# Transformer layer: attention, gated linear recurrence, conv-gated feed-forward with Winograd products

A Trainium2 kernel in Tile, and a series of changes to it. Each change is traced through the code, then its result is given.

The kernel normalises the input, runs causal attention and a chunked gated recurrence, projects both with a residual into `h_`, and then applies a normalised feed-forward block with a convolution gate. The operands of the weight products are split into a high and a low F32R part, and each such product is three matmuls. `Ring` streams weight blocks in the order of `plan` through five `raw` tiles into five `whi`/`wlo` slots, or into the tiles that `aside` gives for a few keys, and `done` releases a block after its last product. For `f` of 2 and above, `up` forms gate and value halves from seven Winograd products, four of them over the sums `T[1]` to `T[4]`, and `down` adds the down projection into `h_` with DVE. PE keeps the order of the code under `manual_schedule`; the other engines are ordered by tracked dependencies and by the slots of each tag.

## The inputs

The reference program's inputs, by name, type and shape:

~~~text
x: float32 [1, 1024, 1024]
norm1_g: float32 [1, 1024]
w_in: float32 [1, 1024, 3584]
attn_norm_g: float32 [1, 512]
hgrn_norm_g: float32 [1, 512]
hgrn_lb_logits: float32 [2, 512]
w_out: float32 [1, 1024, 1024]
norm2_g: float32 [1, 1024]
w_up: float32 [1, 1024, 5632]
conv_w: float32 [1, 3, 2816]
conv_b: float32 [1, 2816]
w_down: float32 [1, 2816, 1024]
final_norm_g: float32 [1024]
~~~

## The kernel

This version passes the check below. Parts that the changes do not touch are left out, as marked.

~~~python
import math
from contextlib import ExitStack
import concourse.bass as bass
import concourse.tile as tile
from concourse import mybir
from concourse._compat import with_exitstack
from concourse.masks import make_identity
F32 = mybir.dt.float32
F32R = mybir.dt.float32r
I32 = mybir.dt.int32
AF = mybir.ActivationFunctionType
ALU = mybir.AluOpType
PSUM = bass.MemoryType.PSUM
P = 128
SEQ = 1024
DM = 1024
NCT = DM // P
H2 = 512
NH = 8
DH = 64
NG = 4
NFF = 22
EPS = 1e-6
KS = 4
BIG = 1e30
V_G1 = 0
V_AG = 8
V_HG = 12
V_LB = 16
V_G2 = 24
V_CW = 32
V_CB = V_CW + 3 * NFF
V_GF = V_CB + NFF
V_N = V_GF + 8
def f32(ap):
    return ap.bitcast(F32)
class Ring:
    RAWS, DEPTH = 5, 5
    def __init__(self, nc, pool, plan):
        self.nc, self.pool = nc, pool
        self.plan, self.at, self.live, self.n = list(plan), 0, {}, 0
        self.raws = 0
        self.aside = {}
    def raw(self, src=None):
        t = self.pool.tile([P, H2], F32, tag="raw", name=f"raw{self.raws}", bufs=self.RAWS)
        self.raws += 1
        if src is not None:
            t = t[:, : src.shape[-1]]
            self.nc.sync.dma_start(t, src)
        return t
    def fill(self, count=99):
        while count and self.at < len(self.plan):
# ... lines 53 to 63 left out
            else:
                self.n += 1
                hi = self.pool.tile([P, H2], F32R, tag="whi", name=f"whi{i}", bufs=self.DEPTH)
                lo = self.pool.tile([P, H2], F32R, tag="wlo", name=f"wlo{i}", bufs=self.DEPTH)
# ... lines 68 to 70 left out
    def get(self, key):
        return self.live[key]
    def done(self, key):
        del self.live[key]
        self.n -= key not in self.aside
        self.fill()
class Mix:
    def __init__(self, nc, w):
        self.nc, self.w = nc, w
    def part(self, i):
        return self.w[:, H2 * i : H2 * (i + 1)]
    def a11(self, ring):
        self.g0, self.v0, self.v1 = (ring.raw(self.part(i)) for i in range(3))
        return self.g0
    def s1(self, ring):
        self.s = ring.raw()
        self.nc.vector.tensor_add(self.s, self.v0, self.v1)
        self.nc.vector.tensor_sub(self.v0, self.g0, self.v0)
        return self.s
    def s2(self, ring):
        self.nc.vector.tensor_sub(self.s, self.s, self.g0)
        return self.s
    def a12(self, ring):
        self.g1 = ring.raw(self.part(3))
        return self.g1
    def s3(self, ring):
        return self.v0
    def s4(self, ring):
        self.nc.vector.tensor_sub(self.s, self.g1, self.s)
        return self.s
    def a22(self, ring):
        return self.v1
class Fill:
    def __init__(self):
        self.q, self.credit = [], 0.0
    def add(self, *gens):
        self.q += gens
    def run(self, us=1e9):
        self.credit += us
        while self.q and self.credit > 0:
            c = next(self.q[0], None)
            if c is None:
                self.q.pop(0)
            else:
                self.credit -= c
        if us > 1e6:
            self.credit = 0.0
@with_exitstack
def hybrid_kernel(ctx: ExitStack, tc: tile.TileContext, xT, w_qk, w_tok, w_hg, w_out, w_up,
                  w_down, vecs, amask, hmask, out):
    nc = tc.nc
    PE, DVE, ACT, POOL = nc.tensor, nc.vector, nc.scalar, nc.gpsimd
    ctx.enter_context(tc.manual_schedule(engines={mybir.EngineType.PE}))
    def pool(name, side, **kw):
        return tc.tile_pool(name=name, bufs=1, side=side, reuse_waits="tile", **kw)
    cpool = ctx.enter_context(pool("const", "left"))
    ringp = ctx.enter_context(pool("ring", "left"))
    ACT.preload_act_table_set("natural_log_exp_and_others")
    vec = cpool.tile([P, V_N], F32, name="vec")
    ident = cpool.tile([P, P], F32, name="ident")
    ones = cpool.tile([P, P], F32, name="ones")
    lb = cpool.tile([P, 2 * NG], F32, name="lb")
    epst = cpool.tile([P, 1], F32, name="epst")
    R1T = cpool.tile([P, 8], F32, name="R1T")
    DVE.memset(epst, EPS)
    DVE.memset(ones, 1.0)
    make_identity(nc, ident)
    halves = [slice(0, H2), slice(H2, SEQ)]
    plan = []
    def want(key, src):
        plan.append(((key, 0), src[:, 0:H2]))
        plan.append(((key, 1), src[:, H2 : 2 * H2]))
    def want_tok(key, g):
        for i in range(4):
            plan.append(((key, i), w_tok[g, i // 2, :, (i % 2) * H2 : (i % 2 + 1) * H2]))
    def want_hg(kind, h):
        want((kind, h), w_hg[4 * {"hq": 0, "hf": 1, "hg": 2}[kind] + h])
# ... lines 148 to 168 left out
    for hf in range(2):
        for d in range(0, NCT, 2):
            for part in range(2):
                for e in (d, d + 1):
                    plan.append(((("out", hf, e), part), w_out[e, :, part * H2 : (part + 1) * H2]))
    def want_down(fs):
        for i in range(2):
            for f in fs:
                plan.append(((("dn", f), i), w_down[f, :, i * H2 : (i + 1) * H2]))
    def part(f, i):
        return w_up[f, :, H2 * i : H2 * (i + 1)]
    for f in range(NFF):
        if f < 2:
            plan += [((x, f), part(f, i)) for x, i in (("a11", 0), ("a12", 3), ("a21", 1), ("a22", 2))]
        else:
            m = Mix(nc, w_up[f])
            plan += [((x, f), getattr(m, x)) for x in ("a11", "a12", "s1", "s2", "s4", "s3", "a22")]
        if f == 1 or (f > 2 and f % 2 == 0):
            want_down((f // 2 * 2 - 2, f // 2 * 2 - 1) if f > 1 else (0, 1))
    want_down((NFF - 2, NFF - 1))
    ring = Ring(nc, ringp, plan)
    def col(j):
        return vec[:, j : j + 1]
    def rstd(y, ms, t, ss, inv):
        ACT.activation(t, ss, AF.Ln, bias=epst, scale=inv)
        ACT.activation(y, t, AF.Exp, scale=-0.5)
        DVE.tensor_scalar(ms, ss, inv, EPS, op0=ALU.mult, op1=ALU.add)
        DVE.tensor_mul(t, y, y)
        DVE.scalar_tensor_tensor(ms, t, -0.5, ms, op0=ALU.mult, op1=ALU.mult)
        DVE.scalar_tensor_tensor(y, ms, 1.5, y, op0=ALU.add, op1=ALU.mult)
        return y
    rv_cm = pool("rv", "right")
    rv = rv_cm.__enter__()
    def rtile(name, dt=F32):
        return rv.tile([P, H2], dt, tag="r", name=name, bufs=8)
    def vtile(shape, dt, name):
        return rv.tile(shape, dt, tag="v", name=name, bufs=2)
    u_cm = pool("u", "left")
    up_ = u_cm.__enter__()
    uhi = up_.tile([P, NCT, SEQ], F32R, name="uhi")
    ulo = up_.tile([P, NCT, SEQ], F32R, name="ulo")
    R1 = up_.tile([P, SEQ], F32, name="R1")
    ps1_cm = pool("ps1", "left", space=PSUM)
    ps1 = ps1_cm.__enter__()
    def bank(tag, name):
        return ps1.tile([P, H2], F32, tag=tag, name=name, bufs=2)
    at_cm = pool("at", "right")
    at = at_cm.__enter__()
    TB = 3
    def aside(i):
        return tuple(at.tile([P, H2], F32R, tag=x, name=f"{x}w{i}", bufs=TB) for x in ("th", "tl"))
    ring.aside = {(("qk", 1), i): aside for i in range(2)}
    ring.aside["a12", 1] = None
    nc.sync.dma_start(vec, vecs)
    xts = {}
    for hf in range(2):
        xts[hf] = vtile([P, NCT, H2], F32, f"xt{hf}")
        for c in range(NCT):
            nc.sync.dma_start(xts[hf][:, c], xT[c, :, halves[hf]])
            if hf == 0 and c in (0, 3):
                ring.fill(2)
    ring.fill()
    sums = {}
    def scale_x(hf, c):
        t = halves[hf]
        x = xts[hf][:, c]
        ACT.mul(uhi[:, c, t], x, col(V_G1 + c))
        DVE.scalar_tensor_tensor(ulo[:, c, t], x, col(V_G1 + c), f32(uhi[:, c, t]), op0=ALU.mult, op1=ALU.subtract)
    def square_x(hf, c):
        x = xts[hf][:, c]
        if c == 0:
            sums[hf] = rtile(f"sums{hf}")
            ACT.activation(sums[hf], x, AF.Square)
        else:
            sq = rtile(f"sq{hf}_{c}")
            ACT.activation(sq, x, AF.Square)
            (POOL if c in (2, 4) else DVE).tensor_add(sums[hf], sums[hf], sq)
    def rms1(hf):
        ss = bank("t", f"ss{hf}")
        PE.matmul(ss, ones, sums[hf], start=True, stop=True)
        st = bank("t", f"sst{hf}")
        for i in range(4):
            PE.matmul(st[:, i : i + 1], sums[hf][:, i * P : (i + 1) * P], ones[:, 0:1], start=True, stop=True)
        rstd(R1[:, halves[hf]], rtile(f"ms{hf}"), rtile(f"rt{hf}"), ss, 1.0 / DM)
        tm = cpool.tile([P, 8], F32, name=f"rst{hf}")
        rstd(R1T[:, 4 * hf : 4 * hf + 4], tm[:, 0:4], tm[:, 4:8], st[:, 0:4], 1.0 / DM)
    for c in range(NCT):
        scale_x(0, c)
    for c in range(NCT):
        square_x(0, c)
    def dense(key, hf, evac, last, tag="mm"):
        t = halves[hf]
        ps = bank(tag, f"p{key}{hf}".translate({ord(x): "_" for x in "(', )"}))
        for c in range(NCT):
            hi, lo = ring.get((key, c // 4))
            s = slice((c % 4) * P, (c % 4 + 1) * P)
            PE.matmul(ps, hi[:, s], uhi[:, c, t], start=(c == 0), stop=False)
            PE.matmul(ps, hi[:, s], ulo[:, c, t], start=False, stop=False)
            PE.matmul(ps, lo[:, s], uhi[:, c, t], start=False, stop=(c == NCT - 1))
            if last and c % 4 == 3:
                ring.done((key, c // 4))
            yield 0.65
        evac(ps)
    def tok(key, t, evac, last):
        ps = bank("mm", f"p{key}_{t}")
        tk = slice(t * P, (t + 1) * P)
        for c in range(NCT):
            hi, lo = ring.get((key, c // 2))
            s = slice((c % 2) * 256, (c % 2 + 1) * 256)
            PE.matmul(ps[:, :256], uhi[:, c, tk], hi[:, s], start=(c == 0), stop=False)
            PE.matmul(ps[:, :256], uhi[:, c, tk], lo[:, s], start=False, stop=False)
            PE.matmul(ps[:, :256], ulo[:, c, tk], hi[:, s], start=False, stop=(c == NCT - 1))
            if last and c % 2 == 1:
                ring.done((key, c // 2))
            yield 0.33
        evac(t, ps)
    def two(kind, i, evac):
        key = f"{kind}_{i}"
        for e in range(2):
            o = bank("mm", f"p{key}_{e}")[:, :256]
            tk = slice((2 * i + e) * P, (2 * i + e + 1) * P)
            for c in range(NCT):
                hi, lo = ring.get((key, c // 2))
                s = slice((c % 2) * 256, (c % 2 + 1) * 256)
                PE.matmul(o, uhi[:, c, tk], hi[:, s], start=(c == 0), stop=False)
# ... lines 294 to 303 left out
    if True:
        mask = at.tile([P, SEQ], F32, name="mask")
        nc.sync.dma_start(mask, amask)
        NQ = 2
        kls = []
        for i in range(NQ):
            kl = at.tile([P, SEQ], F32R, name=f"kl{i}")
# ... lines 311 to 313 left out
        def qk_half(h, hf, last, tag="mm"):
            t = halves[hf]
            def evac(ps):
                if hf == 0:
                    qk[h] = (at.tile([P, SEQ], F32R, tag="qs", name=f"qs{h}", bufs=NQ),
                             at.tile([P, SEQ], F32R, tag="kh", name=f"kh{h}", bufs=NQ), kls[h % NQ])
                qs, kh, kl = qk[h]
                x = at.tile([P, H2], F32, tag="x", name=f"x{h}_{hf}")
# ... lines 322 to 329 left out
        def qk_block(h):
            return [qk_half(h, 0, False), qk_half(h, 1, True)]
        def v_evac(g):
            def evac(t, ps):
                if g not in vs:
                    vs[g] = vtile([P, 8, 4, P], F32R, f"v{g}")
                dst = vs[g][:, t]
                src = ps[:, :256].rearrange("p (h e) -> p h e", h=4)
                ACT.mul(dst[:, :, 0:64], src, R1T[:, t : t + 1])
                DVE.scalar_tensor_tensor(dst[:, :, 64:128], src, R1T[:, t : t + 1], f32(dst[:, :, 0:64]),
                                         op0=ALU.mult, op1=ALU.subtract)
            return evac
        def score_steps(h, j):
            Ps = []
            qs, kh, kl = qk[h]
            for i in range(2):
                qb = 2 * j + i
                n = (qb + 1) * P
                Pt = at.tile([P, (5 + i + 2 * (j % 2)) * P], F32, tag=f"P{j % 2}{i}", name=f"P{h}_{qb}")
                st = at.tile([P, 4], F32, tag="st", name=f"st{h}_{qb}", bufs=6)
                Ps.append(Pt)
                for k0 in range(0, n, H2):
                    w = min(n, k0 + H2) - k0
                    S = bank("s", f"S{h}_{qb}_{k0}")
# ... lines 354 to 369 left out
        def value_steps(h, j, Ps):
            A, B = Ps
            O = bank("o", f"O{h}_{j}")
            V = vs[h // 4]
            parts = {}
            def tr(i):
                T = bank("t", f"T{h}_{j}_{i}")
# ... lines 377 to 387 left out
                th = at.tile([P, H2], F32R, tag="th", name=f"th{h}_{j}_{i}", bufs=TB)
                tl = at.tile([P, H2], F32R, tag="tl", name=f"tl{h}_{j}_{i}", bufs=TB)
# ... lines 390 to 392 left out
            def pv(i):
                th, tl = parts.pop(i)
                last = i == j
                v0, v1 = V[:, 2 * i, h % 4, :], V[:, 2 * i + 1, h % 4, :]
                PE.matmul(O[:, 0:256], v0, th[:, 0:256], start=(i == 0), stop=False)
                PE.matmul(O[:, 0:256], v0, tl[:, 0:256], start=False, stop=False)
                o_, m_ = (O[:, 0:256], slice(256, 512)) if not last else (O[:, 128:256], slice(256, 384))
                PE.matmul(o_, v1, th[:, m_], start=False, stop=False)
                PE.matmul(o_, v1, tl[:, m_], start=False, stop=last)
            def end():
                ot = at.tile([64, 256], F32, tag="ot", name=f"ot{h}_{j}", bufs=2)
                ACT.copy(ot, O[64:128, 0:256])
                r0 = 64 * (h % 2)
                DVE.tensor_add(raw[h // 2, j // 2][r0 : r0 + 64, (j % 2) * 256 : (j % 2 + 1) * 256], O[0:64, 0:256], ot)
# ... lines 407 to 413 left out
        def late_pv():
            pv, i, end = pending.pop(0)
            pv(i)
            if end:
                end()
        def iv_evac(g):
            def evac(t, ps):
                nonlocal iv
                if iv is None:
                    iv = vtile([P, 8, 512], F32, "iv")
                ACT.mul(iv[:, t, 256 * g : 256 * (g + 1)], ps[:, :256], R1T[:, t : t + 1])
            return evac
# ... lines 426 to 492 left out
    attn_lo = mix.tile([P, 4, SEQ], F32R, name="attn_lo")
    rec_hi0 = mix.tile([P, 4, H2], F32R, name="rec_hi0")
    def gtile(name, dt=F32):
        return mix.tile([P, H2], dt, tag="g", name=name, bufs=4)
# ... lines 497 to 499 left out
    with pool("hg", "right") as hg:
        hm = hg.tile([P, P], I32, name="hm")
        nc.sync.dma_start(hm, hmask)
        def ht(tag, nm, bufs=1):
            return hg.tile([P, H2], F32, tag=tag, name=nm, bufs=bufs)
        def sigmoid(dst, src):
            ACT.activation(dst, src, AF.Exp, scale=-1.0)
            ACT.activation(dst, dst, AF.Ln, bias=1.0)
            ACT.activation(dst, dst, AF.Exp, scale=-1.0)
        gate = {}
        def f_half(h, hf, last):
            def evac(ps):
                nm = f"{h}_{hf}"
                A, B = ht("A", "A" + nm, 2), ht("B", "B" + nm, 2)
                DVE.tensor_mul(A, ps, R1[:, halves[hf]])
                DVE.tensor_scalar_max(A, A, -40.0)
                sigmoid(A, A)
                DVE.tensor_scalar(A, A, lb[:, NG + h : NG + h + 1], lb[:, h : h + 1], op0=ALU.mult, op1=ALU.add)
                DVE.tensor_scalar(B, A, -1.0, 1.0, op0=ALU.mult, op1=ALU.add)
                ACT.activation(A, A, AF.Ln)
                gate[h, hf] = [A, B]
            return dense(("hf", h), hf, evac, last)
        def q_half(h, hf, last):
            def evac(ps):
                nm = f"{h}_{hf}"
                E, F = ht("E", "E" + nm, 2), ht("F", "F" + nm)
                DVE.tensor_mul(E, ps, R1[:, halves[hf]])
                DVE.tensor_scalar_max(F, E, -40.0)
                sigmoid(F, F)
                POOL.tensor_mul(E, E, F)
                gate[h, hf].append(E)
            return dense(("hq", h), hf, evac, last)
        G = {}
        def g_half(h, hf, last):
            def evac(ps):
                nm = f"{h}_{hf}"
                g_, F = gtile("G" + nm) if h < 2 else rtile("G" + nm), ht("F", "Fg" + nm)
                DVE.tensor_mul(g_, ps, R1[:, halves[hf]])
                DVE.tensor_scalar_max(F, g_, -40.0)
                sigmoid(F, F)
                POOL.tensor_mul(g_, g_, F)
                G[h, hf] = g_
            return dense(("hg", h), hf, evac, last)
        def attn_norm(hf):
# ... lines 544 to 553 left out
            R = rstd(ht("rs_y", f"ray{hf}"), ht("rs_m", f"ram{hf}"), ht("F", f"rat{hf}"), ss, 1.0 / 512)
# ... lines 555 to 564 left out
        tm = hg.tile([P, NG], F32, name="lb_m")
        e01 = hg.tile([P, 2 * NG], F32, name="lb_e")
# ... lines 567 to 574 left out
        AT = hg.tile([P, 4, P], F32, name="AT")
        POOL.memset(AT, 0.0)
        state = {}
        def recur(h, hf):
            A, B, E = gate.pop((h, hf))
            nm = f"{h}_{hf}"
            C = ht("C", "C" + nm)
# ... lines 582 to 585 left out
            sm = hg.tile([P, 12], F32, tag="sm", name=f"sm{nm}", bufs=2)
# ... lines 587 to 589 left out
            ex = hg.tile([P, 12], F32, tag="ex", name=f"ex{nm}", bufs=2)
# ... lines 591 to 618 left out
            U = ht("rs_m", f"U{nm}").rearrange("p (c t) -> p c t", c=4)
# ... lines 620 to 627 left out
            if hf == 0:
                state[h] = hg.tile([P, P], F32, tag="carry", name=f"carry{h}", bufs=2)
                POOL.tensor_copy(state[h], U[:, 3])
            yield
            psO = bank("o", f"psO{nm}")
            for c in range(4):
                s = slice(c * P, (c + 1) * P)
                no_state = hf == 0 and c == 0
                PE.matmul(psO[:, s], iv[:, 4 * hf + c, h * P : (h + 1) * P], AT[:, c], start=True, stop=no_state)
                if not no_state:
# ... lines 638 to 640 left out
            yield
            ss = bank("t", f"hss{nm}")
            PE.matmul(ss, ones, sq, start=True, stop=True)
            R = rstd(ht("rs_y", f"rhy{nm}"), ht("rs_m", f"rhm{nm}"), ht("kT", f"rht{nm}"), ss, 1.0 / P)
            r = ht("kT", f"rr{nm}")
            DVE.scalar_tensor_tensor(r, psO, col(V_HG + h), R, op0=ALU.mult, op1=ALU.mult)
            g_ = G[h, hf]
            POOL.tensor_mul(g_, r, g_)
            yield
        def split_rec(hf):
            if hf == 1:
                rec_hi[1] = vtile([P, 4, H2], F32R, "rec_hi1")
            for h in range(NG):
                g_ = G.pop((h, hf))
                rec_lo[h, hf] = (gtile if hf else rtile)(f"rl{h}_{hf}", F32R)
                ACT.copy(rec_hi[hf][:, h], g_)
                DVE.tensor_sub(rec_lo[h, hf], g_, f32(rec_hi[hf][:, h]))
        def weave(chain, us, n, other=None, skip=0):
            for i, _ in enumerate(chain):
                fill.run(us / n)
                if other and i >= skip:
                    next(other, None)
            fill.run()
# ... lines 664 to 667 left out
        for h in range(NG):
            fill.add(g_half(h, 0, False), g_half(h, 1, True))
            weave(recur(h, 0), 10.4, 5, norms[h - 1] if h in (1, 2) else None, 2)
            if h + 1 < NG:
                fill.add(f_half(h + 1, 0, False), q_half(h + 1, 0, False))
                weave(recur(h, 1), 10.4, 5)
                fill.add(f_half(h + 1, 1, True), q_half(h + 1, 1, True))
                if h < 2:
# ... lines 676 to 680 left out
        u_cm.__exit__(None, None, None)
        hp_cm = pool("hres", "left")
        hp = hp_cm.__enter__()
        h_ = hp.tile([P, NCT, SEQ], F32, name="h")
        op_cm = pool("op", "left")
        op = op_cm.__enter__()
        def otile(tag, name, bufs):
            return op.tile([P, H2], F32, tag=tag, name=name, bufs=bufs)
        accs = {}
        def out_pair(hf, d0):
            t = halves[hf]
            ps, xr = {}, {}
            for part in range(2):
                for d in (d0, d0 + 1):
                    key = ("out", hf, d)
                    if part == 0:
                        xr[d] = otile("g", f"xr{hf}_{d}", 2)
                        nc.sync.dma_start(xr[d], xT[d, :, t])
                        ps[d] = bank("mm", f"po{hf}_{d}")
                    hi, lo = ring.get((key, part))
                    for c in range(4):
                        s = slice(c * P, (c + 1) * P)
                        if part == 0:
                            mhi, mlo = attn_hi[:, c, t], attn_lo[:, c, t]
                        else:
                            mhi, mlo = rec_hi[hf][:, c], rec_lo[c, hf]
                        PE.matmul(ps[d], hi[:, s], mhi, start=(part == 0 and c == 0), stop=False)
                        PE.matmul(ps[d], hi[:, s], mlo, start=False, stop=False)
                        PE.matmul(ps[d], lo[:, s], mhi, start=False, stop=(part == 1 and c == 3))
                        if c == 3:
                            ring.done((key, part))
                        yield 0.65
                    if part == 1:
                        DVE.tensor_add(h_[:, d, t], ps[d], xr[d])
                        sq = None if d == 0 else otile("w", f"sq2_{hf}_{d}", 1)
                        if d == 0:
                            accs[hf] = otile("q", f"acc{hf}", 1)
                            ACT.activation(accs[hf], h_[:, d, t], AF.Square)
                        else:
                            ACT.activation(sq, h_[:, d, t], AF.Square)
                            if d < NCT - 1:
                                POOL.tensor_add(accs[hf], accs[hf], sq)
                            else:
                                accs[hf, 1] = sq
        split_rec(0)
        fill.add(*[out_pair(0, d) for d in range(0, NCT, 2)])
        weave(recur(NG - 1, 1), 41.5, 5)
        split_rec(1)
    u2_cm = [pool(f"u2{hf}", "left") for hf in range(2)]
    u2 = [None, None]
    def norm2(hf):
        t = halves[hf]
        ss = bank("t", f"ss2_{hf}")
        PE.matmul(ss, ones, accs[hf], start=True, stop=False)
        PE.matmul(ss, ones, accs[hf, 1], start=False, stop=True)
        yield
        if hf:
            ms, y, tt = otile("cv", "r2m_1", 2), otile("cv", "r2y_1", 2), otile("w", "r2t_1", 1)
        else:
            ms, y, tt = (n2p.tile([P, H2], F32, name=f"r2{x}_0") for x in "myt")
        R = rstd(y, ms, tt, ss, 1.0 / DM)
        for c in range(NCT):
            if hf:
                uf = otile("wq"[c % 2], f"uf2_1_{c}", 1)
            else:
                uf = n2p.tile([P, H2], F32, tag="uf", name=f"uf2_0_{c}", bufs=2)
            DVE.scalar_tensor_tensor(uf, h_[:, c, t], col(V_G2 + c), R, op0=ALU.mult, op1=ALU.mult)
            hi, lo = u2[hf][c]
            ACT.copy(hi, uf)
            DVE.tensor_sub(lo, uf, f32(hi))
        yield
    def operand(hf, n, tag):
        hi = u2p[hf].tile([P, n, H2], F32R, tag=tag + "h", name=f"{tag}h{hf}")
        lo = u2p[hf].tile([P, n, H2], F32R, tag=tag + "l", name=f"{tag}l{hf}")
        return [(hi[:, c], lo[:, c]) for c in range(n)]
    u2p = [u2_cm[0].__enter__()]
    u2[0] = operand(0, NCT, "b1")
    fill.add(*[out_pair(1, d) for d in range(0, NCT, 2)])
    fill.run(2.0)
    with pool("n2", "left") as n2p:
        weave(norm2(0), 41.5, 2)
    mix_cm.__exit__(None, None, None)
    rv_cm.__exit__(None, None, None)
    u2p.append(u2_cm[1].__enter__())
    b12 = operand(1, KS, "b12")
    u2[1] = b12 + operand(1, NCT - KS, "b22")
    b11, b21, b22 = u2[0][0:KS], u2[0][KS : 2 * KS], u2[1][KS : 2 * KS]
    T = {x: operand(1, KS, f"T{x}") for x in (1, 2, 3)}
    with pool("ff", "right") as ff:
        acts = {}
        psu = psd = None
        def act_pair(name):
            return tuple(ff.tile([P, H2], F32R, tag=x, name=f"{x}{name}", bufs=5) for x in ("ahi", "alo"))
        ring.aside["a12", 1] = lambda i: act_pair(f"w{i}")
        ring.fill()
        def prod(ps, key, rhs, start, stop, last):
            hi, lo = ring.get(key)
            for n, (bhi, blo) in enumerate(rhs):
                s = slice(n * P, (n + 1) * P)
                PE.matmul(ps, hi[:, s], bhi, start=(start and n == 0), stop=False)
                PE.matmul(ps, hi[:, s], blo, start=False, stop=False)
                PE.matmul(ps, lo[:, s], bhi, start=False, stop=(stop and n == len(rhs) - 1))
            if last:
                ring.done(key)
        def plain(f, which, hf, last, ps):
            for i, x in enumerate(("a11", "a12") if which == "g" else ("a21", "a22")):
                prod(ps, (x, f), u2[hf][i * KS : (i + 1) * KS], i == 0, i == 1, last)
        gates = {}
        def conv(f, hf, g, src, val):
            gates[hf] = g
            cv = otile("cv", f"cv{f}_{hf}", 2)
            ACT.activation(cv, src, AF.Identity, bias=col(V_CB + f), scale=col(V_CW + 2 * NFF + f))
            def tap(j, dst, x):
                DVE.scalar_tensor_tensor(dst, x, col(V_CW + j * NFF + f), dst, op0=ALU.mult, op1=ALU.add)
            tap(1, cv[:, 1:], g[:, : H2 - 1])
            tap(0, cv[:, 2:], g[:, : H2 - 2])
            if hf:
                tap(1, cv[:, 0:1], gates[0][:, H2 - 1 :])
                tap(0, cv[:, 0:2], gates[0][:, H2 - 2 :])
            ACT.activation(cv, cv, AF.Gelu)
            DVE.tensor_mul(cv, val(), cv)
            ahi, alo = acts[f, hf] = act_pair(f"{f}_{hf}")
            ACT.copy(ahi, cv)
            DVE.tensor_sub(alo, cv, f32(ahi))
        def plain_conv(f, hf, pg, pv):
            g = otile("g", f"g{f}_{hf}", 2)
            ACT.copy(g, pg)
            conv(f, hf, g, pg, lambda: pv)
        def joined(tag, name, n, pair):
            x = otile(tag, name, n)
            DVE.tensor_add(x, f32(pair[0]), f32(pair[1]))
            return x
        def split(pair, x, eng=POOL):
            ACT.copy(pair[0], x)
            eng.tensor_sub(pair[1], x, f32(pair[0]))
        def sums_123(c):
            x12 = joined("q", f"x12_{c}", 1, b12[c])
            x = joined("w", f"x22_{c}", 1, b22[c])
            DVE.tensor_sub(x, x, x12)
            for part in b11[c]:
                DVE.tensor_sub(x12, x12, f32(part))
            split(T[1][c], x12)
            split(T[3][c], x, DVE)
            for part in b11[c]:
                DVE.tensor_add(x, x, f32(part))
            split(T[2][c], x)
        def sums_4(c):
            x2 = joined("w", f"t2_{c}", 1, T[2][c])
            x21 = joined("q", f"x21_{c}", 1, b21[c])
            DVE.tensor_sub(x21, x21, x2)
            split(T[4][c], x21)
        n2 = norm2(1)
        p0 = {"g": bank("mm", "p0g"), "v": bank("mm", "p0v")}
        plain(0, "g", 0, False, p0["g"])
        next(n2)
        next(n2)
        plain(0, "v", 0, False, p0["v"])
        p1 = bank("s", "p1g0")
        plain(1, "g", 0, False, p1)
        tc.keep_in_program_order(ACT.preload_act_table_set("gelu_and_others"))
        plain_conv(0, 0, p0["g"], p0["v"])
        q0 = {"g": bank("s", "p1g"), "v": bank("o", "p1v")}
        for which in "gv":
            plain(0, which, 1, True, q0[which])
        plain_conv(0, 1, q0["g"], q0["v"])
        p1 = {("g", 0): p1}
        for which, hf in (("g", 1), ("v", 0), ("v", 1)):
            p1[which, hf] = bank("t" if which == "v" else "o", f"p1{which}{hf}")
            plain(1, which, hf, hf == 1, p1[which, hf])
        for hf in range(2):
            plain_conv(1, hf, p1["g", hf], p1["v", hf])
        ps1_cm.__exit__(None, None, None)
        T[4] = operand(1, KS, "b12")
        late = [(sums_123, c) for c in range(KS)] + [(sums_4, c) for c in range(KS)]
        with pool("psu", "left", space=PSUM) as psu, pool("psd", "left", space=PSUM) as psd:
            def up(f):
                def one(i, x, rhs):
                    prod(ps[i], (x, f), rhs, True, True, True)
                ps = {}
                for i in (1, 2, 5, 6, 3, 7, 4):
                    ps[i] = psu.tile([P, H2], F32, tag="u", name=f"p{i}_{f}", bufs=5)
                g0, q, w = otile("g", f"g{f}_0", 2), otile("q", f"q{f}", 1), otile("w", f"w{f}", 1)
                one(1, "a11", b11)
                ACT.copy(g0, ps[1])
                one(2, "a12", b21)
                one(5, "s1", T[1])
                one(6, "s2", T[2])
                DVE.tensor_add(q, ps[6], g0)
                DVE.tensor_add(g0, ps[2], g0)
                DVE.tensor_add(w, ps[5], q)
                one(3, "s4", b22)
                g1 = otile("g", f"g{f}_1", 2)
                DVE.tensor_add(g1, ps[3], w)
                one(7, "s3", T[3])
                DVE.tensor_add(q, ps[7], q)
                DVE.tensor_add(w, ps[7], w)
                one(4, "a22", T[4])
                def val0():
                    DVE.tensor_add(q, ps[4], q)
                    return q
                conv(f, 0, g0, g0, val0)
                conv(f, 1, g1, g1, lambda: w)
            def down_block(fs, d, t, name, ps=None):
                w = t.stop - t.start
                hf = t.start // H2
                a = slice(t.start % H2, t.start % H2 + w)
                s = slice((d % 4) * P, (d % 4 + 1) * P)
                if ps is None:
                    ps = psd.tile([P, H2], F32, tag="d", name=name, bufs=3)
                for n, f in enumerate(fs):
                    hi, lo = ring.get((("dn", f), d // 4))
                    ahi, alo = acts[f, hf]
                    PE.matmul(ps[:, :w], hi[:, s], ahi[:, a], start=(n == 0), stop=False)
                    PE.matmul(ps[:, :w], hi[:, s], alo[:, a], start=False, stop=False)
                    PE.matmul(ps[:, :w], lo[:, s], ahi[:, a], start=False, stop=(n == len(fs) - 1))
                DVE.tensor_add(h_[:, d, t], ps[:, :w], h_[:, d, t])
            def down(fs):
                for i in range(2):
                    for hf in range(2):
                        for d in range(4 * i, 4 * i + 4):
                            down_block(fs, d, halves[hf], f"pd{fs[0]}_{hf}_{d}")
                            if late and d % 2 == 1:
                                fn, c = late.pop(0)
                                fn(c)
                    for f in fs:
                        ring.done((("dn", f), i))
            down((0, 1))
            for f in range(2, NFF):
                up(f)
                if f > 2 and f % 2 == 0:
                    down((f - 2, f - 1))
            tc.keep_in_program_order(ACT.preload_act_table_set("natural_log_exp_and_others"))
            pieces = [slice(0, 512), slice(512, 768), slice(768, 1024)]
            def final(k):
                t = pieces[k]
                w = t.stop - t.start
                ss = psu.tile([P, H2], F32, tag="u", name=f"ssf{k}", bufs=5)
                for i in range(4):
                    PE.matmul(ss[:, :w], ones, facc[k][i], start=(i == 0), stop=(i == 3))
                R, ms, tt = (ttile(x, f"rf{x}_{k}", 2) for x in "ymt")
                rstd(R[:, :w], ms[:, :w], tt[:, :w], ss[:, :w], 1.0 / DM)
                yield
                for d in range(NCT):
                    (POOL if d % 3 == 2 else DVE).tensor_mul(h_[:, d, t], h_[:, d, t], R[:, :w])
                    nc.sync.dma_start(out[d, :, t], h_[:, d, t])
                    yield
            u2_cm[1].__exit__(None, None, None)
            u2_cm[0].__exit__(None, None, None)
            op_cm.__exit__(None, None, None)
            tp_cm = pool("tail", "left")
            tp = tp_cm.__enter__()
            def ttile(tag, name, bufs):
                return tp.tile([P, H2], F32, tag=tag, name=name, bufs=bufs)
            facc = {}
            tail = iter(())
            for k, t in enumerate(pieces):
                w = t.stop - t.start
                facc[k] = [None] * 4
                for d in range(NCT):
                    ps = None if d % 2 else psu.tile([P, H2], F32, tag="u", name=f"pdl{k}_{d}", bufs=5)
                    down_block((NFF - 2, NFF - 1), d, t, f"pdl{k}_{d}", ps)
                    i = d - 4 if d >= 6 else d % 2
                    if facc[k][i] is None:
                        facc[k][i] = ttile(f"acc{i}", f"facc{k}_{i}", 2)[:, :w]
                        ACT.activation(facc[k][i], h_[:, d, t], AF.Square)
                    else:
                        sq = ttile("sq", f"sqf{k}_{d}", 4)[:, :w]
                        ACT.activation(sq, h_[:, d, t], AF.Square)
                        (DVE if i else POOL).tensor_add(facc[k][i], facc[k][i], sq)
                    ACT.mul(h_[:, d, t], h_[:, d, t], col(V_GF + d))
                    if d >= 2:
# ... lines 952 to 959 left out
_ARGS = ["xT", "w_qk", "w_tok", "w_hg", "w_out", "w_up", "w_down", "vecs", "amask", "hmask"]
def _layout(inputs):
    import numpy as np
    a = {k: np.asarray(v) for k, v in inputs.items()}
    c = np.ascontiguousarray
    x, w_in = a["x"][0], a["w_in"][0]
    d = {"xT": c(x.T).reshape(8, P, SEQ)}
    def blocks(w, n):
        return c(w.reshape(8, P, n, P).transpose(2, 1, 0, 3)).reshape(n, P, 1024)
    wq, wk = w_in[:, 0:512].reshape(DM, 8, 1, 64), w_in[:, 512:1024].reshape(DM, 8, 1, 64)
    d["w_qk"] = blocks(np.concatenate([wq, wk], axis=2).reshape(DM, 1024), 8)
    wt = np.stack([w_in[:, 1024:1536], w_in[:, 2560:3072]])
    d["w_tok"] = c(wt.reshape(2, 2, 4, P, 2, 256).transpose(0, 4, 1, 3, 2, 5)).reshape(4, 2, P, 1024)
# ... lines 973 to 975 left out
    d["w_up"] = c(np.concatenate([g[:, :, 0], v[:, :, 0], v[:, :, 1], g[:, :, 1]], axis=2))
    d["w_down"] = c(a["w_down"][0]).reshape(NFF, P, DM)
    rows = [a["norm1_g"][0].reshape(8, P), a["attn_norm_g"][0].reshape(4, P), a["hgrn_norm_g"][0].reshape(4, P),
            a["hgrn_lb_logits"].reshape(8, P), a["norm2_g"][0].reshape(8, P), a["conv_w"][0].reshape(66, P),
# ... lines 980 to 987 left out
def kernel(**inputs):
    import numpy as np
    import concourse.bacc as _bacc
    import concourse.tile as _tile
    from concourse import mybir as _mybir
    from concourse.bass_utils import run_bass_kernel_spmd as _run
    lay = _layout(inputs)
    nc = _bacc.Bacc("TRN2", target_bir_lowering=False, num_devices=1)
    arrays, args = {}, []
    for name in _ARGS:
        v = lay[name]
        arrays[f"in_{name}_dram"] = v
        args.append(nc.dram_tensor(f"in_{name}_dram", v.shape, _mybir.dt.from_np(v.dtype), kind="ExternalInput").ap())
    args.append(nc.dram_tensor("out_0_dram", (8, P, SEQ), F32, kind="ExternalOutput").ap())
    with _tile.TileContext(nc) as tc:
        hybrid_kernel(tc, *args)
    r = _run(nc, [arrays], core_ids=[0])
    o = r.results[0]["out_0_dram"]
    return np.ascontiguousarray(np.asarray(o).reshape(DM, SEQ).T).reshape(1, SEQ, DM)
~~~

## The check

Each version is built for the chip and then run in the instruction-level simulator with its race detector on. The run must end, and the outputs must be finite and agree with the reference within bounds. A version can fail by a data race (a PSUM bank conflict among them), a semaphore race, a deadlock, NaN or inf, wrong values, a read of memory that it has not written, or a refusal by the build. The simulator fills memory that was never written with NaN and refuses most reads of bytes that still belong to an earlier tile. Tile gives a tile its slot at its first write; tiles of one tag take their slots in the order in which the code first writes them, while other ready work may be reordered; a deadlock over slots is found when the kernel is built.

## Change 1, to the kernel above

~~~diff
--- before.py
+++ after.py
@@ -810,19 +810,18 @@
             x = otile(tag, name, n)
             DVE.tensor_add(x, f32(pair[0]), f32(pair[1]))
             return x
-        def split(pair, x, eng=POOL):
+        def split(pair, x):
             ACT.copy(pair[0], x)
-            eng.tensor_sub(pair[1], x, f32(pair[0]))
+            POOL.tensor_sub(pair[1], x, f32(pair[0]))
         def sums_123(c):
             x12 = joined("q", f"x12_{c}", 1, b12[c])
-            x = joined("w", f"x22_{c}", 1, b22[c])
+            x = joined("g", f"x22_{c}", 2, b22[c])
             DVE.tensor_sub(x, x, x12)
-            for part in b11[c]:
-                DVE.tensor_sub(x12, x12, f32(part))
+            split(T[3][c], x)
+            x11 = joined("w", f"x11_{c}", 1, b11[c])
+            DVE.tensor_sub(x12, x12, x11)
             split(T[1][c], x12)
-            split(T[3][c], x, DVE)
-            for part in b11[c]:
-                DVE.tensor_add(x, x, f32(part))
+            DVE.tensor_add(x, x, x11)
             split(T[2][c], x)
         def sums_4(c):
             x2 = joined("w", f"t2_{c}", 1, T[2][c])
@@ -847,6 +846,9 @@
         for which, hf in (("g", 1), ("v", 0), ("v", 1)):
             p1[which, hf] = bank("t" if which == "v" else "o", f"p1{which}{hf}")
             plain(1, which, hf, hf == 1, p1[which, hf])
+            if which == "g":
+                for c in range(KS):
+                    sums_123(c)
         for hf in range(2):
             plain_conv(1, hf, p1["g", hf], p1["v", hf])
         ps1_cm.__exit__(None, None, None)
~~~

The change rewrites `sums_123` with `x22` in tag "g" and a joined `x11` in "w", and also runs it before `plain_conv(1, ...)`, keeping the calls in `late`. Two things are to be checked: whether the two "g" slots pass from `g0_1` through the `x22` tiles to `g1_0` without a cycle, and whether every `late` read of `b12` precedes the first write of `T[4]`.

Tag "g" has two slots, and its tiles here come in the order `g0_0`, `g0_1`, `x22_0` to `x22_3`, `g1_0`, `g1_1`. `g0_0` is last read by the `gates[0]` taps of `conv(0, 1, ...)`, and `g0_1` by the taps of the same call. The last readers of `x22_c` are the two operations of `split(T[2][c], x)`, so `x22_2` and `x22_3` follow `x22_0` and `x22_1`, and `g1_0` and `g1_1` follow those. Every release of an `x22` tile needs only `b11`, `b12`, `b22`, the `T` tiles, which have tags of their own, and the "q" and "w" tiles of the same or an earlier call. No "g" tile waits for a later one. The `late` repeats take "g" after `g1_1` in the same way.

`T[4] = operand(1, KS, "b12")` takes the `b12` slots at its first writes, which begin with the `ACT.copy` inside `sums_4(0)`. `late` lists four `sums_123` and then four `sums_4`, and `down((0, 1))` pops one at each odd `d`: 2 x 2 x 2 = 8. All reads of `b12`, by PE and by both passes, stand before that copy. The second pass rewrites equal values, and `up(2)` reads them afterwards.

Verdict: it passes the check.

Result: the version passed the check.

## Change 2, on top of change 1

~~~diff
--- before.py
+++ after.py
@@ -183,8 +183,8 @@
         else:
             m = Mix(nc, w_up[f])
             plan += [((x, f), getattr(m, x)) for x in ("a11", "a12", "s1", "s2", "s4", "s3", "a22")]
-        if f == 1 or (f > 2 and f % 2 == 0):
-            want_down((f // 2 * 2 - 2, f // 2 * 2 - 1) if f > 1 else (0, 1))
+        if f >= 2 and f % 2 == 0:
+            want_down((f - 2, f - 1))
     want_down((NFF - 2, NFF - 1))
     ring = Ring(nc, ringp, plan)
     def col(j):
@@ -734,16 +734,9 @@
         PE.matmul(ss, ones, accs[hf], start=True, stop=False)
         PE.matmul(ss, ones, accs[hf, 1], start=False, stop=True)
         yield
-        if hf:
-            ms, y, tt = otile("cv", "r2m_1", 2), otile("cv", "r2y_1", 2), otile("w", "r2t_1", 1)
-        else:
-            ms, y, tt = (n2p.tile([P, H2], F32, name=f"r2{x}_0") for x in "myt")
-        R = rstd(y, ms, tt, ss, 1.0 / DM)
+        R = rstd(*(otile(tag, f"r2{x}_{hf}", n) for x, tag, n in (("y", "cv", 2), ("m", "cv", 2), ("t", "w", 1))), ss, 1.0 / DM)
         for c in range(NCT):
-            if hf:
-                uf = otile("wq"[c % 2], f"uf2_1_{c}", 1)
-            else:
-                uf = n2p.tile([P, H2], F32, tag="uf", name=f"uf2_0_{c}", bufs=2)
+            uf = otile("wq"[c % 2], f"uf2_{hf}_{c}", 1)
             DVE.scalar_tensor_tensor(uf, h_[:, c, t], col(V_G2 + c), R, op0=ALU.mult, op1=ALU.mult)
             hi, lo = u2[hf][c]
             ACT.copy(hi, uf)
@@ -757,8 +750,7 @@
     u2[0] = operand(0, NCT, "b1")
     fill.add(*[out_pair(1, d) for d in range(0, NCT, 2)])
     fill.run(2.0)
-    with pool("n2", "left") as n2p:
-        weave(norm2(0), 41.5, 2)
+    weave(norm2(0), 41.5, 2)
     mix_cm.__exit__(None, None, None)
     rv_cm.__exit__(None, None, None)
     u2p.append(u2_cm[1].__enter__())
@@ -853,7 +845,8 @@
             plain_conv(1, hf, p1["g", hf], p1["v", hf])
         ps1_cm.__exit__(None, None, None)
         T[4] = operand(1, KS, "b12")
-        late = [(sums_123, c) for c in range(KS)] + [(sums_4, c) for c in range(KS)]
+        for c in range(KS):
+            sums_4(c)
         with pool("psu", "left", space=PSUM) as psu, pool("psd", "left", space=PSUM) as psd:
             def up(f):
                 def one(i, x, rhs):
@@ -897,19 +890,15 @@
                     PE.matmul(ps[:, :w], lo[:, s], ahi[:, a], start=False, stop=(n == len(fs) - 1))
                 DVE.tensor_add(h_[:, d, t], ps[:, :w], h_[:, d, t])
             def down(fs):
-                for i in range(2):
+                for d in range(NCT):
                     for hf in range(2):
-                        for d in range(4 * i, 4 * i + 4):
-                            down_block(fs, d, halves[hf], f"pd{fs[0]}_{hf}_{d}")
-                            if late and d % 2 == 1:
-                                fn, c = late.pop(0)
-                                fn(c)
-                    for f in fs:
-                        ring.done((("dn", f), i))
-            down((0, 1))
+                        down_block(fs, d, halves[hf], f"pd{fs[0]}_{hf}_{d}")
+                    if d % 4 == 3:
+                        for f in fs:
+                            ring.done((("dn", f), d // 4))
             for f in range(2, NFF):
                 up(f)
-                if f > 2 and f % 2 == 0:
+                if f % 2 == 0:
                     down((f - 2, f - 1))
             tc.keep_in_program_order(ACT.preload_act_table_set("natural_log_exp_and_others"))
             pieces = [slice(0, 512), slice(512, 768), slice(768, 1024)]
~~~

The change moves `norm2(0)` temporaries from `n2p` to `otile` tags, runs `sums_4` directly instead of through `late`, and puts `down((0, 1))` and its weights after `up(2)`. Two things are to be checked: whether the five `act_pair` slots suffice until `down((0, 1))` frees some, and whether the "q" slot shared by `accs[1]` and the `uf2_0` tiles is released without a cycle.

Five `act_pair` slots serve the block `("a12", 1)` and `acts` of (0,0), (0,1), (1,0), (1,1). The block ends with `plain(1, "g", 1, ...)`, so `acts[2, 0]` takes its slot. `acts[2, 1]` waits for `down((0, 1))`, whose matmuls follow those of `up(2)`, and no product of `up(2)` reads `acts[2, ...]`. This place holds.

`fill.run(2.0)` allows four yields of 0.65. `norm2(0)` then reaches its first `yield`, and `fill.run` adds 20.75. `out_pair(1, 0)` creates `acc1` in "q" after twelve yields, so `acc1` is written in code before `uf2_0_1`, which uses the same single slot. The last reader of `acc1` is `PE.matmul(ss, ones, accs[hf], start=True, stop=False)` in `norm2(1)`, reached by the first `next(n2)`, after `plain(0, "g", 0, False, p0["g"])`.

PE keeps code order. That `plain` reads `u2[0][1]`, which is filled from `uf2_0_1`. So `uf2_0_1` waits for `acc1`, `acc1` for the matmul of `norm2(1)`, that matmul for `plain`, and `plain` for `uf2_0_1`. The circle is closed, and "q" has no second slot.

Verdict: it deadlocks.

Result: the version deadlocked.

~~~text
DeadlockException: Deadlock detected!
Tile uf2_0_1_6196 (needed by I-6197, InstTensorScalarPtr from kernel.py::740) is waiting for a slot of tag 'q' of pool 'op' (bufs=1); all of that tag's slots are held by acc1_6052.
Tile whi130_6546 (needed by I-6548, InstTensorCopy from kernel.py::68) is waiting for a slot of tag 'whi' of pool 'ring' (bufs=5); all of that tag's slots are held by whi124_6281, whi125_6306, whi126_6327, whi127_6345, whi128_6367.
Tile raw135_6602 (needed by I-6603, InstDMACopy from kernel.py::49) is waiting for a slot of tag 'raw' of pool 'ring' (bufs=5); all of that tag's slots are held by raw130_6544, raw131_6562, raw132_6580, raw133_6582, raw134_6584.
If the tiles on a line above must be live at the same time, raise bufs= for their tag or give some of them another tag.
[cut]
~~~

## Change 3, on top of change 1

~~~diff
--- before.py
+++ after.py
@@ -183,8 +183,8 @@
         else:
             m = Mix(nc, w_up[f])
             plan += [((x, f), getattr(m, x)) for x in ("a11", "a12", "s1", "s2", "s4", "s3", "a22")]
-        if f == 1 or (f > 2 and f % 2 == 0):
-            want_down((f // 2 * 2 - 2, f // 2 * 2 - 1) if f > 1 else (0, 1))
+        if f >= 2 and f % 2 == 0:
+            want_down((f - 2, f - 1))
     want_down((NFF - 2, NFF - 1))
     ring = Ring(nc, ringp, plan)
     def col(j):
@@ -853,7 +853,8 @@
             plain_conv(1, hf, p1["g", hf], p1["v", hf])
         ps1_cm.__exit__(None, None, None)
         T[4] = operand(1, KS, "b12")
-        late = [(sums_123, c) for c in range(KS)] + [(sums_4, c) for c in range(KS)]
+        for c in range(KS):
+            sums_4(c)
         with pool("psu", "left", space=PSUM) as psu, pool("psd", "left", space=PSUM) as psd:
             def up(f):
                 def one(i, x, rhs):
@@ -897,19 +898,15 @@
                     PE.matmul(ps[:, :w], lo[:, s], ahi[:, a], start=False, stop=(n == len(fs) - 1))
                 DVE.tensor_add(h_[:, d, t], ps[:, :w], h_[:, d, t])
             def down(fs):
-                for i in range(2):
+                for d in range(NCT):
                     for hf in range(2):
-                        for d in range(4 * i, 4 * i + 4):
-                            down_block(fs, d, halves[hf], f"pd{fs[0]}_{hf}_{d}")
-                            if late and d % 2 == 1:
-                                fn, c = late.pop(0)
-                                fn(c)
-                    for f in fs:
-                        ring.done((("dn", f), i))
-            down((0, 1))
+                        down_block(fs, d, halves[hf], f"pd{fs[0]}_{hf}_{d}")
+                    if d % 4 == 3:
+                        for f in fs:
+                            ring.done((("dn", f), d // 4))
             for f in range(2, NFF):
                 up(f)
-                if f > 2 and f % 2 == 0:
+                if f % 2 == 0:
                     down((f - 2, f - 1))
             tc.keep_in_program_order(ACT.preload_act_table_set("natural_log_exp_and_others"))
             pieces = [slice(0, 512), slice(512, 768), slice(768, 1024)]
~~~

The change drops `late`, runs `sums_4` before the `psu` pool opens, and moves `down((0, 1))` and its planned weights after `up(2)`, with `d` as the outer loop. Two things are to be checked: whether the ring plan supplies "dn" blocks in the order in which `down` takes and releases them, and whether the five `act_pair` slots let `up(2)` and `down((0, 1))` both finish.

For `f` = 2 the plan lists the seven `Mix` blocks and then `want_down((0, 1))`: index 0 of rows 0 and 1, then index 1 of both. `up(2)` takes a11, a12, s1, s2, s4, s3, a22, the plan's order, and releases each after its product. `down` reads index `d // 4`, so index 0 serves `d` 0 to 3 and is released at `d` = 3, and index 1 serves 4 to 7. Four "dn" blocks fit in five slots, and each slot is freed by PE work that precedes its next user.

The five `act_pair` slots go to the block `("a12", 1)` and to `acts` of rows 0 and 1. The block ends with `plain(1, "g", 1, ...)`, so `acts[2, 0]` takes that slot. `acts[2, 1]` waits for `down((0, 1))`, but none of the seven products of `up(2)` reads `acts[2, ...]`, so PE reaches `down` and frees four pairs. `T[1]` to `T[3]` come from the early `sums_123`, and `T[4]` from the direct `sums_4`, all before `up(2)`.

Verdict: it passes the check.

Result: the version passed the check.

## Change 4, on top of change 1

~~~diff
--- before.py
+++ after.py
@@ -846,9 +846,6 @@
         for which, hf in (("g", 1), ("v", 0), ("v", 1)):
             p1[which, hf] = bank("t" if which == "v" else "o", f"p1{which}{hf}")
             plain(1, which, hf, hf == 1, p1[which, hf])
-            if which == "g":
-                for c in range(KS):
-                    sums_123(c)
         for hf in range(2):
             plain_conv(1, hf, p1["g", hf], p1["v", hf])
         ps1_cm.__exit__(None, None, None)
~~~

The change removes the `sums_123` calls that precede `plain_conv(1, ...)`, leaving those in `late`, which run inside `down((0, 1))`. Two things are to be checked: whether the `late` calls fill `T[1]`, `T[2]` and `T[3]` before `sums_4` and `up(2)` read them, and whether the `x22` tiles obtain "g" slots between `g1_1` and the `g2_0` of `up(2)` without a cycle.

`late` lists `sums_123` for four values of `c`, then `sums_4` for the same four. `down((0, 1))` pops one entry at each odd `d`: `i` = 0 gives 2 x 2 = 4 pops, all of them `sums_123`, and `i` = 1 gives the four `sums_4`. `sums_4(c)` reads `T[2][c]`, which `sums_123(c)` wrote. No matmul of `down((0, 1))` reads a `T`, and `down((0, 1))` stands before `up(2)`, so all four sums are written in code before any product uses them. `T[4]` takes the `b12` slots at its first write in `sums_4(0)`, after the last `joined` on `b12`.

The order in "g" is `g1_0`, `g1_1`, `x22_0` to `x22_3`, `g2_0`, `g2_1`, over two slots. `g1_0` and `g1_1` end with the taps of `conv(1, 1, ...)`. Those taps need a "cv" slot, which `cv0_1` frees once `acts[0, 1]` is written, and that pair fits in the five `act_pair` slots. Each `x22_c` ends with `split(T[2][c], x)` and waits for nothing from `up(2)`, so `g2_0` and `g2_1` follow `x22_2` and `x22_3`.

Verdict: it passes the check.

Result: the version passed the check.
